# A change to a kernel

A Trainium2 kernel in raw Bass. Each change is traced through the code before it is run; then its result is given, and at the end why.

## The inputs

From the reference program:

~~~python
D_MODEL = 2048
BATCH = 1
SEQ = 256
DEPTH = 1
MEM_LEN = 256
NORM_EPS = 1e-6
DA_HEADS = 8
DA_QK_DIM = 64
DA_V_DIM = 2 * DA_QK_DIM
DA_WIDTH = DA_HEADS * DA_V_DIM
Q_BLOCK = 128
HG_HEADS = 8
HG_DK = 128
HG_DV = 128
HG_WIDTH = HG_HEADS * HG_DV
HG_CHUNK = 64
MIX_WIDTH = DA_WIDTH + HG_WIDTH
DA_Q_COLS = DA_HEADS * 2 * DA_QK_DIM
DA_K_COLS = DA_HEADS * 2 * DA_QK_DIM
DA_V_COLS = DA_WIDTH
HG_KEY_COLS = HG_HEADS * HG_DK
HG_VAL_COLS = HG_HEADS * HG_DV
IN_SIZES = (DA_Q_COLS, DA_K_COLS, DA_V_COLS, HG_KEY_COLS, HG_KEY_COLS, HG_VAL_COLS, HG_VAL_COLS)
IN_COLS = sum(IN_SIZES)
IN_SPLITS = tuple(int(v) for v in np.cumsum(IN_SIZES)[:-1])
REL_BUCKETS = 32
REL_MAX_DIST = 128
CX_HEADS = 4
CX_HEAD_DIM = 128
CX_WIDTH = CX_HEADS * CX_HEAD_DIM
FFN_HIDDEN = ((8 * D_MODEL // 3 + 255) // 256) * 256
POOL_WINDOWS = (2, 4, 8, 16)
POOL_GROUPS = 4
POOL_WIDTH = D_MODEL // 2
POOL_GROUP_DIM = POOL_WIDTH // POOL_GROUPS
GLA_HEADS = 4
GLA_KEY_DIM = D_MODEL // 2
def setup_inputs(seed=0):
    out = dict(first_inputs(seed))
    for name, value in second_inputs(seed + 1).items():
        if name != "x":
            out[name + "_2"] = value
    return out
def setup_inputs(seed=0):
    import zlib
    import numpy as np
    out = dict(_drawn_inputs(seed))
    spreads = {}
    factors = {'mix_post_g': 2.951,
     'cross_pre_g': 3.73,
     'cross_post_g': 10.401,
     'ffn_pre_g': 3.147,
     'ffn_post_g': 44.586,
     'da_subln_g': 3.522,
     'hg_onorm_g': 5.03,
     'b_gate_2': 11.634,
     'pool_scale_2': 125.068,
     'gla_norm_2': 154.625,
     'b_branch_gates_2': 64.0,
     'norm_ffn_post_2': 25.089,
     'norm_mix_pre_2': 4.238,
     'w_gate_up_2': 3.65,
     'norm_mix_post_2': 21.239}
    for name, (base, spread) in spreads.items():
        noise = np.random.default_rng([zlib.crc32(name.encode()), seed]).standard_normal(out[name].shape)
        drawn = base * np.exp(spread * noise) if base else spread * noise
        out[name] = __import__('jax').numpy.asarray(drawn.astype(out[name].dtype))
    for name, factor in factors.items():
        out[name] = (out[name] * factor).astype(out[name].dtype)
    return out
~~~

## The kernel

This version passes the check below. Parts that the changes do not touch are left out, as marked.

~~~python
from contextlib import ExitStack
import numpy as np
import concourse.bass as bass
from concourse import mybir
F32 = mybir.dt.float32
F32R = mybir.dt.float32r
U8 = mybir.dt.uint8
ACT = mybir.ActivationFunctionType
ALU = mybir.AluOpType
AXX = mybir.AxisListType.X
P = 128
D = 2048
T = 256
# ... lines 14 to 22 left out
NR, NH, LA = 4, 4, 3
# ... lines 24 to 45 left out
class Sides:
    def __init__(self, *tasks):
        self.live = [[next(t), n, t] for n, t in enumerate(tasks)]
    def behind(self, slot):
        while self.live:
            item = min(self.live, key=lambda i: i[:2])
            if item[0] > slot:
                return
            at = next(item[2], None)
            if at is None:
                self.live.remove(item)
            else:
                item[0] = at
def build(nc, A, out, scratch):
    ctx = ExitStack()
    with ctx:
        def sb(name, shape, dt=F32):
            return ctx.enter_context(nc.sbuf_tensor(name, shape, dt))
        def sem(name):
            return ctx.enter_context(nc.semaphore(name))
# ... lines 66 to 71 left out
        X = sb("X", [P, 2, D])
        AR = sb("AR", [P, 9 * 2048])
        SP4 = sb("SP4", [P, 1024])[:, :]
        EYE = sb("EYE", [P, 320])
# ... lines 76 to 78 left out
        SM = sb("SM", [P, 512])
        RR = sb("RR", [P, 1, T])
        NEG = sb("NEG", [P, 16])
        PS = ctx.enter_context(nc.psum_tensor("PS", [P, 8, 512], F32))
# ... lines 83 to 96 left out
        def two_parts(banks):
            both = PS[:, banks[0]:banks[1] + 1, :]
            return both[:, :, 0:T], both[:, :, T:2 * T]
        def in_pass(ap, p):
            return ap[:, 512 * p:512 * p + 512].rearrange("p (c t) -> p c t", t=T)
        slots, passes, unit, turns = [], {}, {}, [0]
        NORMED = ["q0", "cq", "Fg0", "K0", "Hg0"]
        THIRD = [("k0", 0), ("ckv1", 0), ("LR", 0)]
        w_in, w_in2 = A["w_in"][0], A["w_in_2"][0]
        def one_pass(name, w, k0, nk, c0, n, units):
            per = min(nk, 1024 // n)
            ids = []
# ... lines 109 to 156 left out
        for j in range(4):
            by_columns(f"ya{j}", A["w_branch_a_2"][0], 8, 512 * j, 2)
# ... lines 159 to 162 left out
        for j in range(4):
            by_columns(f"G1{j}", w_in2, 16, 9232 + 512 * j, 2)
        for j in range(4):
            by_columns(f"yb{j}", A["w_branch_b_2"][0], 16, 512 * j, 2)
# ... lines 167 to 173 stand in the diff
            return groups[name][-1]
        def tail_of(name):
            return [i for n in (("co2", "co3") if name == "co3" else (name,)) for i in groups[n]][-4:]
        def head_of(name):
            return [i for i in groups[name] if i not in tail_of(name)]
        on_pool = {i for n in ("cq", "co0", "co1", "Fg0", "Hg0") for i in groups[n][1:2]} | {first("K0")}
        pool_before = [sum(j in on_pool for j in range(i)) for i in range(len(slots) + 1)]
        s_eye, s_gains, s_load, s_memld = sem("eye_loaded"), sem("gains_loaded"), sem("setup_loaded"), sem("mem_loaded")
        s_x, s_xt, s_table = sem("x_loaded"), [sem(f"x_turned_loaded_{c}") for c in range(4)], sem("table_wanted")
        s_scr, s_hank, s_gb = sem("bias_rows_stored"), sem("bias_hankel_loaded"), sem("gain_rows_loaded")
        s_wp, s_gu, s_out = sem("w_pool_loaded"), sem("w_gate_up_loaded"), sem("out_stored")
        s_raw = [sem(f"raw_loaded_{r}") for r in range(NR)]
        s_hi, s_lo_v, s_lo_p = sem("high_made"), sem("low_made_by_vector"), sem("low_made_by_pool")
        s_slot, s_half = sem("slot_multiplied"), sem("first_half_multiplied")
        s_init = sem("pool_constants_set")
        s_low_sum = sem("low_sum_copied")
# ... lines 190 to 247 left out
        low_sum = {}
# ... lines 249 to 263 left out
        before = {}
# ... lines 265 to 279 left out
        SETUP = first("k0")
        HEAD = [first("q1") + 4 * h for h in range(4)] + [first("f0") + 3 * h for h in range(4)]
        MEMT = [HEAD[i // 2] + 1.5 + i % 2 for i in range(8)]
        FSIDE = [first("qh0"), first("qh1")]
        DA_NORM = [first("i1"), first("i1") + 3]
        HG_START = [first("f1") + 2, first("i0") - 0.5]
# ... lines 286 to 289 left out
        DECAY = first("K1")
# ... lines 291 to 320 left out
        HG_LEVELS = [[128, 64, 32, 16], [0, 1, 2, 4, 8]]
        hg_plan, hg_last, hg_done = [], [], []
        for x in range(4):
            j, part = x // 2, x % 2
            plan, at, done = level_plan(HG_LEVELS[part], HG_START[j] + (5, 0)[part], 6, 2, (0, 0, 0), hg_at)
# ... lines 326 to 328 left out
        HG_OUT = [max([first("g0")] + hg_last[2 * j:2 * j + 2]) + 1 for j in range(2)]
        HG_TURN = [max(HG_OUT[j] + 5, DA_OUT + 4 + 2 * j) for j in range(2)]
        gla_plan, gla_done = [], []
        for j in range(2):
            plan, at, done = level_plan([0, 1, 2, 4, 8, 16, 32, 64, 128], DECAY + (17, 25)[j], 8, 1, hg_done[j], gla_at)
# ... lines 334 to 338 left out
        XT, MT = [U(4, 2).rearrange("p (k t) -> p k t", t=T)] * 2
        ODA = U(3).rearrange("p (b h d) -> p b h d", b=2, h=8)
        KK, BB, QH, EE = U(4), U(5), U(6), U(7)
        GT, ATT, ATTX = U(1), U(0), SP4
# ... lines 343 to 363 left out
        def level_homes(x):
            j, part = x // 2, x % 2
            cs = slice(1024 * j, 1024 * j + 1024)
            return QH[:, cs], KK[:, cs], BB[:, cs], (EE, U(8))[part][:, cs], ATT[:, cs], ATTX[:, 512 * j:512 * j + 512]
        def gla_homes(j):
            cs = slice(1024 * j, 1024 * j + 1024)
# ... lines 370 to 383 left out
        X_HALF = [(half, b) for half in range(2) for b in range(2)]
# ... lines 385 to 387 left out
        def head_rows(n):
            cs = slice(1024 * (n % 2), 1024 * (n % 2) + 1024)
            return U((3, 4)[n // 2])[:, cs].rearrange("p (n d) -> p n d", d=P), U((1, 6)[n // 2])[:, cs]
        def head_ticks(n):
            at = DA_NORM[n] if n < 2 else HG_OUT[n - 2] + 1.5
            return [hg_at(at + d) for d in (0, 0.5, 1, 2.5)]
        def tensor(g):
            def mm(o, l, r, start, stop):
                return g.matmul(o, l, r, start=start, stop=stop, skip_group_check=True)
            def turn(o, i):
                return g.transpose(o, i, ident)
            def wait_low(i):
                if i in on_pool:
                    g.wait_ge(s_lo_p, pool_before[i + 1])
                else:
                    g.wait_ge(s_lo_v, i + 1 - pool_before[i + 1])
            def wait_unit(name, p=0):
                if name in norm_of and p == 0:
                    if name != "q0":
                        g.wait_ge(s_nlo, 8 * norm_of[name] + 2)
                elif (name, p) in before:
                    for s, v in free_of[before[name, p]]:
                        g.wait_ge(s, v)
                if (name, p) in AFTER_ROW:
                    g.wait_ge(s_rr, AFTER_ROW[name, p])
            def parts(i):
# ... lines 414 to 446 stand in the diff
                wait_unit(name)
                for i in groups[name]:
                    if i in tail:
                        break
                    wait_low(i)
                    hi, lo = parts(i)
                    for j in range(2):
                        if ready:
                            g.wait_ge(*ready(k))
                        end = i == last(name) and j == 1
                        for b in range(2):
                            o, bs = PS[:, banks[b], :], slice(b * P, b * P + P)
                            mm(o, L[:, k, bs], hi[:, j, :], k == 0, False)
                            mm(o, H[:, k, bs], lo[:, j, :], False, False)
                            t = mm(o, H[:, k, bs], hi[:, j, :], False, end)
# ... lines 462 to 464 left out
                    t.then_inc(s_slot, 1)
                    sides.behind(i)
                if tail:
                    for b in range(2):
                        o, bs = PS[:, banks[b], :], slice(b * P, b * P + P)
                        for n, i in enumerate(tail):
                            wait_low(i)
                            hi, lo = parts(i)
# ... lines 473 to 477 left out
                            if b:
                                t.then_inc(s_slot, 1)
                        if b == 0:
                            t.then_inc(s_vh, 1)
            def by_token_halves(name, H, L):
# ... lines 483 to 485 left out
                for i in head_of(name):
                    wait_low(i)
                    hi, lo = parts(i)
# ... lines 489 to 497 left out
                    t.then_inc(s_slot, 1)
                    sides.behind(i)
                for b in range(2):
                    c, bs = k, slice(b * P, b * P + P)
                    for n, i in enumerate(tail_of(name)):
# ... lines 503 to 509 left out
                        hi, lo = parts(i)
# ... lines 511 to 516 left out
                        if b:
                            t.then_inc(s_slot, 1)
                        elif i == last(group):
                            t.then_inc(s_half, 1)
            def norm(n):
                banks = NORM_BANKS[n]
                def turn_over(i, blk):
                    if blk == 0:
                        for name in NORM_AFTER[n]:
                            if banks[i] in unit[name, 0]:
                                g.wait_ge(*free_of[name, 0][unit[name, 0].index(banks[i])])
                    g.wait_ge(s_xv, 8 * (n - 1) + 4 * blk + i // 2 + 1)
                    for c in range(2):
                        cc = 2 * i + c
                        t = turn(PS[:, banks[i], c * T + blk * P:c * T + blk * P + P], X[:, blk, cc * P:cc * P + P])
                    if blk:
                        t.then_inc(s_tr, 1)
                for blk in range(2):
                    for i in range(8):
                        turn_over(i, blk)
# ... lines 537 to 544 stand in the diff
                turn(PS[:, bank, 0:P], w[:, 0, :])
                turn(PS[:, bank, P:T], w[:, 1, :]).then_inc(s_rtr, 1)
            def setup_task():
                yield SETUP + 2
                g.wait_ge(s_load, 80)
                mm(PS[0:8, 6, 0:384], setup[0:32, 768:776], setup[0:32, 0:384], True, True).then_inc(s_set_m, 1)
                yield SETUP + 14
                g.wait_ge(s_hank, 16)
                for c in range(2):
                    for b in range(2):
# ... lines 555 to 560 left out
                        mm(PS[:, 6 + b, :], flip, U(3)[:, 512 * j:512 * j + 512], True, True).then_inc(s_set_m, 1)
# ... lines 562 to 568 left out
            def head_task(h):
# ... lines 570 to 595 left out
                mm(PS[:, 7, 0:P], aT[:, T:384], V[:, 0, vs], False, True).then_inc(s_av, 1)
# ... lines 597 to 635 left out
            def hg_out_task(half):
                av = ATT.rearrange("p (h b t) -> p h b t", h=8, b=2)
                at = HG_OUT[half]
# ... lines 639 to 724 left out
            def gla_out_task():
                at = lambda h, s: ATT2[:, (2 * h + s) * P:(2 * h + s) * P + P]
# ... lines 727 to 730 left out
                for blk in range(2):
                    for h in range(4):
                        vs, o = slice(512 * h, 512 * h + 512), PS[:, 4 + h, :]
                        if blk == 0:
                            mm(o, at(h, 0), V2[:, 0, vs], True, True).then_inc(s_go, 1)
                        else:
# ... lines 737 to 741 left out
                            mm(o, AX2[:, h * P:h * P + P], V2[:, 0, vs], False, True).then_inc(s_go, 1)
# ... lines 743 to 754 left out
            sides = Sides(row_task(0), setup_task(), keys_task(), *[head_task(h) for h in range(8)],
# ... lines 756 to 758 left out
            def ffn(f):
                tag, inputs, (hidH, hidL) = "FH"[f], FFN_IN[f], FFN_HID[f]
                for p, (a, b) in enumerate(PARTS):
# ... lines 762 to 764 left out
                    for c in range(4):
                        if p == 2 and c == 3:
                            by_token_halves(f"{tag}o{p}_{c}", hidH, hidL)
# ... lines 768 to 774 stand in the diff
            by_feature("q1", A_HL)
            by_feature("k1", A_HL)
            by_token("v1", AH, AL)
# ... lines 778 to 813 left out
            wait_low(first("LR"))
            hi, lo = parts(first("LR"))
# ... lines 816 to 818 left out
            t.then_inc(s_slot, 1)
# ... lines 820 to 836 left out
        def scalar(g):
            made = [0]
            def act(o, i, f=ACT.Copy, scale=1.0, bias=0.0, accum=None):
                return g.activation(o, i, f, bias=bias, scale=scale, accum_out=accum)
            def upto(n):
                while made[0] <= min(n, len(slots) - 1):
                    i = made[0]
                    made[0] += 1
                    m = slots[i][1] * slots[i][2]
                    g.wait_ge(s_raw[i % NR], 16 * (i // NR + 1))
                    if i >= NH:
# ... lines 848 to 869 stand in the diff
                    sides.behind(i - 0.5)
                    sides.behind(i)
                upto(tail_of(name)[-1])
                half(0)
                upto(tail_of(name)[-1] + 1)
                half(1)
            def norm(n, H, next_slot):
                gain = ("cross_pre_g", "ffn_pre_g", "norm_mix_pre_2", "norm_ffn_pre_2")[n - 1]
                g.wait_ge(s_slot, last((None, "wo3", "cq", "Fu10", "yb3")[n]) + 1)
                for i in range(8):
                    if i == 2:
                        upto(next_slot + 1)
                    g.wait_ge(s_tr, 8 * (n - 1) + i + 1)
                    for c in range(2):
# ... lines 884 to 889 stand in the diff
                    for c in range(2):
# ... lines 891 to 897 stand in the diff
                    for b in range(2):
                        t = act(o[:, b, :], PS[:, banks[b], :], scale=row_col[n][:, b:b + 1])
# ... lines 900 to 906 stand in the diff
                    if 4 * n + q:
                        g.wait_ge(s_rsq, 4 * n + q)
                    if n == 0:
                        g.wait_ge(s_x, 16 * q + 16)
                    act(SP4, X[:, b, 1024 * half:1024 * half + 1024], ACT.Square,
                        accum=ss[:, b, half:half + 1]).then_inc(s_rsq, 1)
                yield at + (5, 4.5)[n == 0]
                g.wait_ge(s_rrs, n + 1)
                g.wait_ge(s_rsq, 4 * n + 4)
                act(SP4[:, 0:T].rearrange("p (b n) -> p b n", b=2),
                    row_col[n].unsqueeze(2).broadcast_to([P, 2, P])).then_inc(s_rw, 1)
                yield at + 6.5
# ... lines 919 to 924 left out
            def setup_task():
                yield SETUP + 3
# ... lines 927 to 973 left out
            def f_task(j):
                cs = slice(1024 * j, 1024 * j + 1024)
                yield FSIDE[j] + 1.5
                g.wait_ge(s_free_v, read_v[f"f{j}"])
                act(KK[:, cs], KK[:, cs], ACT.Sigmoid).then_inc(s_f_a, 1)
                yield FSIDE[j] + 4.5
                g.wait_ge(s_f_v, 8 * j + 5)
                act(BB[:, cs], BB[:, cs], ACT.Ln).then_inc(s_f_a, 1)
# ... lines 982 to 996 left out
            def da_out_task():
                for i in range(4):
                    yield DA_OUT + 1 + i
                    g.wait_ge(s_mxt, i + 1)
                    g.wait_ge(s_slot, last("g1") + 1)
# ... lines 1002 to 1025 left out
            def decay_task():
# ... lines 1027 to 1032 left out
                for j, at, f, scale, bias in ((0, 7, ACT.Exp, -1.0, 0.0), (1, 9, ACT.Exp, -1.0, 0.0),
                                              (0, 10, ACT.Ln, 1.0, 1.0), (1, 11, ACT.Ln, 1.0, 1.0)):
                    yield DECAY + at
                    hs = slice(1024 * j, 1024 * j + 1024)
                    g.wait_ge(s_z_a, 4 * j + 4 if f == ACT.Exp else 9 + j)
                    act(U(4)[:, hs], U(4)[:, hs], f, scale=scale, bias=bias).then_inc(s_z_a, 1)
# ... lines 1039 to 1066 left out
            sides = Sides(row_task(0), setup_task(), mem_task(), keys_task(), *[head_task(h) for h in range(8)], f_task(0), f_task(1),
# ... lines 1068 to 1073 left out
            def tokens(i, n, halves):
# ... lines 1075 to 1079 left out
                for c in range(2 if name == "co" else 3):
                    done = 8 * i + 2 * c
                    def evict(banks):
                        square(0, c, banks, done)
                        g.wait_ge(s_tmul, done + 1)
                        square(1, c, banks, done + 1)
                    through(f"{name}{c}", evict)
                def half(b):
                    if name == "co":
                        done = 8 * i + 4 + 2 * b
                        if b:
                            g.wait_ge(s_slot, last("co2") + 1)
# ... lines 1092 to 1096 left out
                    if b:
                        g.wait_ge(s_slot, last(f"{name}3") + 1)
# ... lines 1099 to 1102 left out
            def ffn(f):
# ... lines 1104 to 1112 left out
                for p, (a, b) in enumerate(PARTS):
                    for j in range(a, b):
# ... lines 1115 to 1117 left out
                        def up(banks):
                            g.wait_ge(s_glu, count + j + 1)
                            hl = slice(4 * (j - a), 4 * (j - a) + 4)
# ... lines 1121 to 1123 left out
                    for c in range(4):
                        cs = slice(512 * c, 512 * c + 512)
                        def copy(banks):
                            act(M23[:, :, cs], PS[:, banks[0]:banks[1] + 1, :]).then_inc(s_free_a, 1)
# ... lines 1128 to 1130 left out
                        def half(k):
                            square(k, 3)
                        if p == 2 and c == 3:
                            through_halves(f"{tag}o2_3", half)
# ... lines 1135 to 1144 stand in the diff
                def evict(banks):
                    g.wait_ge(s_hank, 16)
                    g.wait_ge(s_set_v, 11)
                    coled(V[:, :, 512 * j:512 * j + 512], 0)(banks)
                return evict
# ... lines 1150 to 1156 left out
            def i_home(j):
                def evict(banks):
                    g.wait_ge(s_oda, 8)
                    coled(VI[:, :, 512 * j:512 * j + 512], 0)(banks)
# ... lines 1161 to 1186 left out
            def low_rank(banks):
                act(GL, PS[0:16, banks[0], T:2 * T]).then_inc(s_low_sum, 1)
# ... lines 1189 to 1222 left out
            for j in range(4):
                for p, ids in enumerate(passes[f"yb{j}"]):
                    n = 2 * j + p
                    for i in ids:
                        upto(i + LA)
                        sides.behind(i - 0.5)
                        if i == ids[-1]:
                            g.wait_ge(s_slot, i + 1)
                            act(in_pass(SPARE, p), two_parts(unit[f"yb{j}", p])[1]).then_inc(s_low_sum, 1)
# ... lines 1232 to 1238 left out
        def vector(g):
# ... lines 1240 to 1252 left out
            def upto(n):
                while made[0] <= min(n, len(slots) - 1):
                    i = made[0]
                    made[0] += 1
                    if i in on_pool:
                        continue
                    m, h = slots[i][1] * slots[i][2], i % NH
# ... lines 1260 to 1277 stand in the diff
                    sides.behind(i - 0.5)
                    sides.behind(i)
                upto(tail_of(name)[-1])
                half(0)
                upto(tail_of(name)[-1] + 1)
                half(1)
            def norm(n, H, L, next_slot):
                gain = ("cross_pre_g", "ffn_pre_g", "norm_mix_pre_2", "norm_ffn_pre_2")[n - 1]
                for i in range(8):
                    if i == 2:
                        upto(next_slot + 1)
# ... lines 1289 to 1293 left out
            def first_norm():
                for i in range(8):
                    g.wait_ge(s_nhi, i + 1)
                    for c in range(2):
                        t = stt(AL[:, 2 * i + c, :], XT[:, 2 * i + c, :], gcol("mix_pre_g", 2 * i + c),
# ... lines 1299 to 1305 stand in the diff
                    to, r = in_pass(o, p), RR[:, 0:1, :].broadcast_to([P, 2, T])
                    g.wait_ge(s_low_sum, count)
                    step(tt(to, high, to, ALU.add))
                    g.wait_ge(s_rr, n + 1)
                    if k is None:
                        t = tt(to, to, r, ALU.mult)
                    else:
                        t = stt(to, to, k, r, ALU.mult, ALU.mult)
                    t.then_inc(s_free_v, 1)
                return evict
            def mean(o, i, n):
# ... lines 1317 to 1329 stand in the diff
                g.wait_ge(s_load, 80)
                g.tensor_copy(MASK[:, :, :].rearrange("p a b -> p (a b)"), U(8)[:, 0:1024]).then_inc(s_set_v, 1)
                tt(lam[:, :, 0, :], lam[:, :, 0, :], lam[:, :, 1, :], ALU.mult).then_inc(s_set_v, 1)
# ... lines 1333 to 1336 left out
                yield SETUP + 3
                g.wait_ge(s_set_m, 1)
                tt(setup[0:8, 384:768], PS[0:8, 6, 0:384], setup[0:8, 384:768], ALU.add).then_inc(s_set_v, 1)
                yield SETUP + 4
# ... lines 1341 to 1364 left out
            def keys_task():
# ... lines 1366 to 1368 left out
                for p in range(2):
                    tt(in_pass(KT, p), in_pass(KT, p), RR[:, 0:1, :].broadcast_to([P, 2, T]), ALU.mult).then_inc(s_kt, 1)
# ... lines 1371 to 1398 left out
            def f_task(j):
                cs = slice(1024 * j, 1024 * j + 1024)
# ... lines 1401 to 1403 left out
                for h in range(4):
                    hs, c = slice(1024 * j + T * h, 1024 * j + T * h + T), 4 * j + h
                    ts(KK[:, hs], KK[:, hs], oml[:, c:c + 1], lb[:, c:c + 1], ALU.mult, ALU.add).then_inc(s_f_v, 1)
                g.wait_ge(s_f_v, 8 * j + 4)
                g.tensor_scalar(BB[:, cs], KK[:, cs], 2.0 ** -62, None, ALU.max).then_inc(s_f_v, 1)
                yield FSIDE[j] + 4.5
                g.wait_ge(s_f_v, 8 * j + 5)
                ts(KK[:, cs], KK[:, cs], -1.0, 1.0, ALU.mult, ALU.add).then_inc(s_f_v, 1)
                yield FSIDE[j] + 6
                g.wait_ge(s_f_a, 2 * j + 2)
                g.wait_ge(s_init, 3)
                for h in range(2):
                    hs = slice(1024 * j + 512 * h, 1024 * j + 512 * h + 512)
                    g.tensor_tensor_scan(BB[:, hs], SM[:, :], BB[:, hs], 0.0, ALU.mult, ALU.add).then_inc(s_f_v, 1)
# ... lines 1418 to 1462 left out
            def head_norm_task(n):
                O, junk = head_rows(n)
                ss, r = stat(f"head_ssq{n}", 8), stat(f"head_scale{n}", 8)
                at = head_ticks(n)
# ... lines 1467 to 1517 left out
            def decay_task():
# ... lines 1519 to 1524 left out
                for j in range(2):
                    yield DECAY + 13 + 2 * j
                    hs = slice(1024 * j, 1024 * j + 1024)
# ... lines 1528 to 1530 left out
                    for k in range(2):
                        ks = slice(1024 * j + 512 * k, 1024 * j + 512 * k + 512)
                        g.tensor_tensor_scan(G2[:, ks], SM[:, :], G2[:, ks], 0.0, ALU.mult, ALU.add).then_inc(s_z_v, 1)
            def pool_task():
                src, done = by_head(PP), 0
                for w in range(4):
                    sh, full = 2 ** w, 4 - w
                    for n in range(full):
# ... lines 1539 to 1544 left out
                        cs = slice(2 * w + 2 * n, 2 * w + 2 * n + 2)
# ... lines 1546 to 1604 left out
            sides = Sides(row_task(0), q0_task(), setup_task(), mem_task(), keys_task(), *[head_task(h) for h in range(8)], f_task(0),
# ... lines 1606 to 1628 left out
            def tokens(i, n, halves):
                name, ssq = TOKENS[i], tok_ssq(i)
                def gain(b, c, banks):
                    cs = slice(512 * c, 512 * c + 512)
                    tt(M23[:, b, cs], PS[:, banks[b], :], GB[:, 0, cs], ALU.mult).then_inc(s_tmul, 1)
                for c in range(2 if name == "co" else 3):
                    def evict(banks, p, low):
                        g.wait_ge(s_gb, (16, 32, 64)[i])
                        gain(1, c, banks)
                        g.wait_ge(s_tsq, 8 * i + 2 * c + 1)
                        gain(0, c, banks)
# ... lines 1640 to 1658 left out
            def ffn(f):
# ... lines 1660 to 1662 left out
                for p, (a, b) in enumerate(PARTS):
# ... lines 1664 to 1678 left out
                    for c in range(4):
                        cs = slice(512 * c, 512 * c + 512)
# ... lines 1681 to 1696 left out
                        def half(k):
                            if k:
                                g.wait_ge(s_slot, last(f"{tag}o2_3") + 1)
# ... lines 1700 to 1707 left out
                            tt(LAST[k], M23[:, k, cs], GB[:, 0, cs], ALU.mult).then_inc(s_flast, 1)
# ... lines 1709 to 1729 left out
            def keys(banks, p, low):
                g.wait_ge(s_low_sum, low)
                tt(in_pass(KT, p), two_parts(banks)[0], in_pass(KT, p), ALU.add).then_inc(s_free_v, 1)
# ... lines 1733 to 1746 left out
            def low_rank(banks, p, low):
                g.wait_ge(s_low_sum, low)
# ... lines 1749 to 1759 left out
            for j in range(4):
                def gated(banks, p, low):
                    z, y = in_pass(T0[:, 1024 * j:1024 * j + 1024], p), in_pass(SPARE, p)
                    g.wait_ge(s_low_sum, low)
# ... lines 1764 to 1776 left out
            for j in range(4):
                def mixed(banks, p, low):
                    y = in_pass(SPARE, p)
                    z, hl = in_pass(G1[:, 1024 * j:1024 * j + 1024], p), slice(4 * j + 2 * p, 4 * j + 2 * p + 2)
                    g.wait_ge(s_low_sum, low)
# ... lines 1782 to 1785 left out
                    tt(z, z, in_pass(T0[:, 1024 * j:1024 * j + 1024], p), ALU.add).then_inc(s_yba, 1)
# ... lines 1787 to 1792 left out
        def gpsimd(g):
            made = [0]
            def upto(n):
                while made[0] <= min(n, len(slots) - 1):
                    i = made[0]
                    made[0] += 1
                    if i not in on_pool:
                        continue
                    m, h = slots[i][1] * slots[i][2], i % NH
                    g.wait_ge(s_hi, i + 1)
                    if i == first("K0"):
                        g.wait_ge(s_xv, 8 * 2 + 8)
                    g.tensor_tensor(RL[:, h, 0:m], RAW[:, i % NR, 0:m], RH[:, h, 0:m].bitcast(F32),
                                    ALU.subtract).then_inc(s_lo_p, 1)
            def through(*names):
                for name in names:
                    for i in groups[name]:
                        upto(i + LA)
                        if slots[i][2] > 16:
                            sides.behind(i - 0.5)
                        sides.behind(i)
            def through_halves(name, half):
                for i in head_of(name):
                    upto(i + LA)
                    sides.behind(i - 0.5)
                    sides.behind(i)
                upto(tail_of(name)[-1])
                half(0)
                half(1)
                upto(tail_of(name)[-1] + 2)
# ... lines 1823 to 1829 stand in the diff
                yield SETUP + 3
                g.wait_ge(s_set_v, 5)
                g.dma_start(scratch, setup[0:8, 384:768]).then_inc(s_scr, 16)
                yield SETUP + 5
# ... lines 1834 to 1836 left out
            def mem_task():
                yield SETUP + 11.5
                g.wait_ge(s_mem_v, 1)
                power(stat("mem_scale", 2), stat("mem_mean", 2), 2).then_inc(s_mem_p, 1)
            def zero_task(n, at, home):
                yield at
                g.wait_ge(s_init, 3)
# ... lines 1844 to 1847 left out
                g.memset(home, 0.0).then_inc(s_att0, 1)
# ... lines 1849 to 1857 left out
            def gain_rows(name):
                g.dma_start(U(8), A[name].broadcast_to([P, D])).then_inc(s_gb, 16)
            def weights_task():
                yield first("K0") + 5
                g.dma_start(GU, A["w_gate_up_2"][0]).then_inc(s_gu, 16)
                yield first("Q0")
                g.wait_ge(s_flast, 2)
                g.dma_start(WP, A["w_pool_2"][0].rearrange("g (k p) n -> p g k n", p=P)).then_inc(s_wp, 16)
            def pool_task():
                src, done = by_head(PP), 0
                for w in range(4):
                    sh, full = 2 ** w, 4 - w
                    for n in range(full):
# ... lines 1871 to 1876 left out
                        cs = slice(2 * w + 2 * n, 2 * w + 2 * n + 2)
# ... lines 1878 to 1884 left out
            sides = Sides(row_task(0), setup_task(), mem_task(), zero_task(0, HEAD[7] + 1, ATT),
# ... lines 1886 to 1903 left out
            g.memset(NEG[:, :], -0.5).then_inc(s_init, 1)
            g.memset(SM[:, :], 1.0).then_inc(s_init, 1)
            g.wait_ge(s_init, 2)
            g.memset(SM[:, :].rearrange("p (a b) -> p a b", b=64)[:, :, 0:1], 0.0).then_inc(s_init, 1)
# ... lines 1908 to 1929 left out
        def sync(g):
            xv = A["x"][0].rearrange("(b p) d -> p b d", p=P)
            xt = A["x_turned"].rearrange("p (k t) -> p k t", t=T)
            mv = A["mem"][0].rearrange("(b p) d -> p b d", p=P)
# ... lines 1934 to 1950 stand in the diff
                    g.wait_ge(s_nlo, 8)
                    g.dma_start(setup[0:32, 0:384], A["c_hot"]).then_inc(s_load, 16)
                    g.dma_start(setup[0:8, 384:768], A["c_dead"]).then_inc(s_load, 16)
                    g.dma_start(setup[0:32, 768:776], A["rel_bias"]).then_inc(s_load, 16)
                    g.dma_start(setup[:, 776:1032], A["lambdas"].broadcast_to([P, 256])).then_inc(s_load, 16)
                    g.dma_start(U(8)[:, 0:1024], A["c_mask"]).then_inc(s_load, 16)
                if i in (12, 14, 16, 18):
                    b, hs = i // 16, slice(512 * (i % 4), 512 * (i % 4) + 1024)
                    g.dma_start(MEM[:, b, hs], mv[:, b, hs]).then_inc(s_memld, 16)
# ... lines 1960 to 1963 left out
            for b in range(2):
                for c in range(4):
                    cs = slice(512 * c, 512 * c + 512)
                    g.wait_ge(s_xv, 8 * 4 + 4 * b + c + 1)
                    g.dma_start(ov[:, b, cs], X[:, b, cs]).then_inc(s_out, 16)
# ... lines 1969 to 1988 left out
def kernel(**inputs):
# ... lines 1990 to 2003 left out
    A = {n: nc.dram_tensor("in_" + n, a.shape, mybir.dt.from_np(a.dtype), kind="ExternalInput").ap()
# ... lines 2005 to 2010 left out
~~~

## The check

Each version is built for the chip and then run in the instruction-level simulator with its race detector on. The run must end, and the outputs must be finite and agree with the reference within bounds. A version can fail by a data race, a semaphore race, a deadlock, NaN or inf, wrong values, a read of memory that it has not written, or a refusal by the build. The simulator fills memory that was never written with NaN and refuses most reads of bytes that still belong to an earlier tile.

## Change 1, to the kernel above

~~~diff
--- before.py
+++ after.py
@@ -167,7 +167,12 @@
         for j in range(4):
             by_tokens(f"W{j}", A["w_out_2"][0], 0, 16, 512 * j, 2)
         ffn_groups("H", A["w_ffn_gate_2"][0], A["w_ffn_up_2"][0], A["w_ffn_down_2"][0])
-        groups = {n: [i for ids in passes[n] for i in ids] for n in passes}
+        for n in range(4):
+            slots.insert(2 * n + 1, slots.pop(4 + n))
+        passes["q0"] = [[0, 2, 4, 6], [1, 3, 5, 7]]
+        groups = {n: sorted(i for ids in passes[n] for i in ids) for n in passes}
+        def in_order(name):
+            return sorted((i, p) for p, ids in enumerate(passes[name]) for i in ids)
         def first(name):
             return groups[name][0]
         def last(name):
@@ -414,33 +419,32 @@
                 _, per, w = slots[i]
                 return [R[:, i % NH, 0:per * w].rearrange("p (k n) -> p k n", k=per) for R in (RH, RL)]
             def by_feature(name, HL, ready=None):
-                for p, ids in enumerate(passes[name]):
-                    banks, k = unit[name, p], 0
-                    wait_unit(name, p)
-                    for i in ids:
-                        hi, lo = parts(i)
-                        turned = (i - ids[0]) % 2 == 1 and i > 3
-                        for high in (not turned, turned):
-                            if high:
-                                g.wait_ge(s_hi, i + 1)
-                            else:
-                                wait_low(i)
-                            for j in range(4):
-                                if ready and p == 0:
-                                    g.wait_ge(*ready(k + j))
-                                for c in range(2):
-                                    cs = slice(c * P, c * P + P)
-                                    if high:
-                                        t = mm(PS[:, banks[c], :], hi[:, j, cs],
-                                               HL[:, k + j, :, :].rearrange("p h t -> p (h t)"), k + j == 0, False)
-                                    else:
-                                        t = mm(PS[:, banks[c], 0:T], lo[:, j, cs], HL[:, k + j, 0, :], False, False)
-                            if high == turned:
-                                t.then_inc(s_slot, 1)
-                                sides.behind(i)
-                            else:
-                                sides.behind(i - 0.5)
-                        k += 4
+                for i, p in in_order(name):
+                    banks, k = unit[name, p], 4 * passes[name][p].index(i)
+                    if k == 0:
+                        wait_unit(name, p)
+                    hi, lo = parts(i)
+                    turned = (i - first(name)) % 2 == 1 and i > 3
+                    for high in (not turned, turned):
+                        if high:
+                            g.wait_ge(s_hi, i + 1)
+                        else:
+                            wait_low(i)
+                        for j in range(4):
+                            if ready and p == 0:
+                                g.wait_ge(*ready(k + j))
+                            for c in range(2):
+                                cs = slice(c * P, c * P + P)
+                                if high:
+                                    t = mm(PS[:, banks[c], :], hi[:, j, cs],
+                                           HL[:, k + j, :, :].rearrange("p h t -> p (h t)"), k + j == 0, False)
+                                else:
+                                    t = mm(PS[:, banks[c], 0:T], lo[:, j, cs], HL[:, k + j, 0, :], False, False)
+                        if high == turned:
+                            t.then_inc(s_slot, 1)
+                            sides.behind(i)
+                        else:
+                            sides.behind(i - 0.5)
             def by_token(name, H, L, ready=None):
                 banks, k = unit[name, 0], 0
                 tail = groups[name][-2:] if name == "ckv1" else []
@@ -537,8 +541,10 @@
             def normed(n):
                 return lambda k: (s_nlo, 8 * n + k // 2 + 1)
             def row_task(n):
-                yield first(NORMED[n]) + (6.5, 8.5)[n == 0]
+                yield first(NORMED[n]) + (6.5, 9.5)[n == 0]
                 bank = ROW_BANK[n]
+                if n == 0:
+                    g.wait_ge(s_eye, 16)
                 g.wait_ge(s_nlo, 8 * n + 8)
                 g.wait_ge(s_rw, n + 1)
                 w = SP4[:, 0:T].rearrange("p (b n) -> p b n", b=2)
@@ -768,7 +774,9 @@
                         else:
                             by_token(f"{tag}o{p}_{c}", hidH, hidL,
                                      (lambda k: (s_hlo, 11 * f + a + k // 4 + 1)) if c == 0 else None)
-            g.wait_ge(s_eye, 16)
+            g.wait_ge(s_init, 3)
+            for n in (512, 512, 256):
+                mm(PS[:, 7, 0:n], SM[:, 0:P], SM[:, 0:n], True, True)
             by_feature("q0", A_HL, normed(0))
             by_feature("k0", A_HL)
             by_token("v0", AH, AL)
@@ -848,22 +856,21 @@
                         g.wait_ge(s_slot, i - NH + 1)
                     act(RH[:, i % NH, 0:m], RAW[:, i % NR, 0:m]).then_inc(s_hi, 1)
             def through(name, evict=None, home=None, guard=(), early=None):
-                for p, ids in enumerate(passes[name]):
-                    for i in ids:
-                        upto(i + LA)
-                        if slots[i][2] > 16:
-                            sides.behind(i - 0.5)
-                        if i == ids[-1]:
-                            if early:
-                                early(unit[name, p])
-                            g.wait_ge(s_slot, i + 1)
-                            if home is not None:
-                                for s, v in guard:
-                                    g.wait_ge(s, v)
-                                act(in_pass(home, p), two_parts(unit[name, p])[1]).then_inc(s_low_sum, 1)
-                        if evict and i == last(name):
-                            evict(unit[name, 0])
-                        sides.behind(i)
+                for i, p in in_order(name):
+                    upto(i + LA)
+                    if slots[i][2] > 16:
+                        sides.behind(i - 0.5)
+                    if i == passes[name][p][-1]:
+                        if early:
+                            early(unit[name, p])
+                        g.wait_ge(s_slot, i + 1)
+                        if home is not None:
+                            for s, v in guard:
+                                g.wait_ge(s, v)
+                            act(in_pass(home, p), two_parts(unit[name, p])[1]).then_inc(s_low_sum, 1)
+                    if evict and i == last(name):
+                        evict(unit[name, 0])
+                    sides.behind(i)
             def through_halves(name, half):
                 for i in head_of(name):
                     upto(i + LA)
@@ -884,6 +891,7 @@
                         t = act(H[:, 2 * i + c, :], PS[:, NORM_BANKS[n][i], c * T:c * T + T], scale=gcol(gain, 2 * i + c))
                     t.then_inc(s_nhi, 1)
             def first_norm():
+                upto(0)
                 g.wait_ge(s_gains, 16)
                 for i in range(8):
                     g.wait_ge(s_xt[i // 2], 16)
@@ -891,7 +899,7 @@
                         t = act(AH[:, 2 * i + c, :], XT[:, 2 * i + c, :], scale=gcol("mix_pre_g", 2 * i + c))
                     t.then_inc(s_nhi, 1)
                     if i % 2 and i < 7:
-                        upto(i // 2)
+                        upto(i)
             def coled(o, n):
                 def evict(banks):
                     g.wait_ge(s_rrs, n + 1)
@@ -900,7 +908,7 @@
                     t.then_inc(s_free_a, 1)
                 return evict
             def row_task(n):
-                at = first(NORMED[n]) + (0, 2)[n == 0]
+                at = first(NORMED[n]) + (0, 3)[n == 0]
                 ss = stat(f"row_ssq{n}", 4).rearrange("p (b h) -> p b h", b=2)
                 for q, (half, b) in enumerate(X_HALF):
                     yield at + (0, 1, 2, 2.5)[q]
@@ -1135,10 +1143,10 @@
                         else:
                             through(f"{tag}o{p}_{c}", (copy, None, squares)[p])
             g.dma_start(GC[:, :], A["gains"]).then_inc(s_gains, 16)
-            g.dma_start(EYE[:, :], A["c_eye"]).then_inc(s_eye, 16)
             g.wait_ge(s_init, 1)
             act(stat("table", 1), NEG[:, 0:1]).then_inc(s_table, 1)
             first_norm()
+            g.dma_start(EYE[:, :], A["c_eye"]).then_inc(s_eye, 16)
             through("q0", None, U(0)[:, 0:1024])
             through("k0", None, U(1)[:, 0:1024])
             def v_home(j):
@@ -1260,18 +1268,17 @@
                     g.wait_ge(s_hi, i + 1)
                     tt(RL[:, h, 0:m], RAW[:, i % NR, 0:m], RH[:, h, 0:m].bitcast(F32), ALU.subtract).then_inc(s_lo_v, 1)
             def through(name, evict=None):
-                for p, ids in enumerate(passes[name]):
-                    for i in ids:
-                        upto(i + LA)
-                        if slots[i][2] > 16:
-                            sides.behind(i - 0.5)
-                        if evict and name in NORMED and i == last(name):
-                            g.wait_ge(s_slot, passes[name][0][-1] + 1)
-                            evict(unit[name, 0], 0, low_sum[name, 0])
-                        if evict and i == ids[-1] and (p or name not in NORMED):
-                            g.wait_ge(s_slot, i + 1)
-                            evict(unit[name, p], p, low_sum.get((name, p)))
-                        sides.behind(i)
+                for i, p in in_order(name):
+                    upto(i + LA)
+                    if slots[i][2] > 16:
+                        sides.behind(i - 0.5)
+                    if evict and name in NORMED and i == last(name):
+                        g.wait_ge(s_slot, passes[name][0][-1] + 1)
+                        evict(unit[name, 0], 0, low_sum[name, 0])
+                    if evict and i == passes[name][p][-1] and (p or name not in NORMED):
+                        g.wait_ge(s_slot, i + 1)
+                        evict(unit[name, p], p, low_sum.get((name, p)))
+                    sides.behind(i)
             def through_halves(name, half):
                 for i in head_of(name):
                     upto(i + LA)
@@ -1299,7 +1306,7 @@
                                 AH[:, 2 * i + c, :].bitcast(F32), ALU.mult, ALU.subtract)
                     t.then_inc(s_nlo, 1)
                     if i % 2 and i < 7:
-                        upto(i // 2)
+                        upto(i)
             def rowed(o, n, k=None):
                 def evict(banks, p, count):
                     high = two_parts(banks)[0]
@@ -1317,13 +1324,13 @@
                 return ts(o, i, 1.0 / n, EPS, ALU.mult, ALU.add)
             def row_task(n):
                 ss, total = stat(f"row_ssq{n}", 4).rearrange("p (b h) -> p b h", b=2), stat(f"row_sum{n}", 2)
-                yield first(NORMED[n]) + (3.5, 5.5)[n == 0]
+                yield first(NORMED[n]) + (3.5, 6.5)[n == 0]
                 g.wait_ge(s_rsq, 4 * n + 4)
                 step(red(total, ss, ALU.add))
                 mean(stat(f"row_mean{n}", 2), total, D).then_inc(s_rsum, 1)
             def q0_task():
                 for p in range(2):
-                    yield SETUP + 0.5 + p
+                    yield SETUP + 1.5 + p
                     rowed(U(0)[:, 0:1024], 0, 0.125)(unit["q0", p], p, low_sum["q0", p])
             def setup_task():
                 yield SETUP + 2
@@ -1823,7 +1830,7 @@
             def power(o, i, k):
                 return g.tensor_tensor(o, i, NEG[:, 0:k], ALU.pow)
             def row_task(n):
-                yield first(NORMED[n]) + (4, 6)[n == 0]
+                yield first(NORMED[n]) + (4, 7)[n == 0]
                 g.wait_ge(s_rsum, n + 1)
                 power(row_col[n], stat(f"row_mean{n}", 2), 2).then_inc(s_rrs, 1)
             def setup_task():
@@ -1934,17 +1941,17 @@
             mt = A["mem_turned"].rearrange("p (k t) -> p k t", t=T)
             ov = out[0].rearrange("(b p) d -> p b d", p=P)
             for i, (src, per, w) in enumerate(slots):
-                if i < 4:
-                    ks = slice(4 * i, 4 * i + 4)
-                    g.dma_start(XT[:, ks, :], xt[:, ks, :]).then_inc(s_xt[i], 16)
                 if i >= NR:
                     if i - NR in on_pool:
                         g.wait_ge(s_lo_p, pool_before[i - NR + 1])
                     else:
                         g.wait_ge(s_lo_v, i - NR + 1 - pool_before[i - NR + 1])
                 g.dma_start(RAW[:, i % NR, 0:per * w].rearrange("p (k n) -> p k n", k=per), src).then_inc(s_raw[i % NR], 16)
-                if 4 <= i < 8:
-                    half, b = X_HALF[i - 4]
+                if i in (0, 1, 3, 5):
+                    c = (i + 1) // 2
+                    g.dma_start(XT[:, 4 * c:4 * c + 4, :], xt[:, 4 * c:4 * c + 4, :]).then_inc(s_xt[c], 16)
+                if 6 <= i < 10:
+                    half, b = X_HALF[i - 6]
                     hs = slice(1024 * half, 1024 * half + 1024)
                     g.dma_start(X[:, b, hs], xv[:, b, hs]).then_inc(s_x, 16)
                 if i == 10:
~~~

### Trace

1. The hunks, in order.
   - Slot list: q0's eight slots are interleaved, `passes["q0"]` is rewritten, `groups` is sorted, `in_order` is added.
   - `by_feature`: walks `in_order` instead of pass by pass.
   - Tensor `row_task(0)`: 8.5 becomes 9.5 and gains the `s_eye` wait.
   - Tensor start: the `s_eye` wait gives way to `s_init` 3 and three matmuls from SM into PSUM bank 7.
   - Scalar and vector `through`: `in_order`.
   - Both `first_norm`s: `upto(i)` for `upto(i // 2)`; scalar also gains `upto(0)`.
   - Row and q0 ticks move later by one. The EYE DMA moves after `first_norm()`.
   - Sync: XT loads follow slots 0, 1, 3, 5; X loads follow slots 6 to 9.

2. Slot permutation. Name the q0 slots a0..a3, b0..b3. `slots.insert(2 * n + 1, slots.pop(4 + n))`: n=0 gives a0 b0 a1 a2 a3 b1 b2 b3; n=1 pops b1 at 5 and puts it at 3; n=2 pops b2 at 6 and puts it at 5; n=3 leaves b3 at 7. The result a0 b0 a1 b1 a2 b2 a3 b3 matches `[[0, 2, 4, 6], [1, 3, 5, 7]]`. `on_pool`, `pool_before` and `first("k0")` = 8 are computed afterwards.

3. `by_feature` for q0. Trips: (0,p0,k0), (1,p1,k0), (2,p0,k4), ..., (7,p1,k12). Does any group begin low first, so that the later `k + j == 0` start clears a partial sum? `turned` needs `i > 3`, so slots 0 and 1 go high first; 5 and 7 are turned at k=8 and 12. For other names parity is now taken from `first(name)`; the column passes shown have 16 or 8 K tiles at 4 per slot, so 4 or 2 slots, and parity agrees with the old `ids[0]`.

4. Two groups are now open together. The Trainium skill says a `first_mm` clears its own bank × quadrants only, so sharing would lose sums. Do q0's two units share banks? In the old code `q0_task` evicts pass 0's high half at `SETUP + 0.5`, after all eight slots, while pass 1 had been accumulated; correct values required disjoint units. That holds here too.

5. Ready waits. `if ready and p == 0` skips pass 1. Slot 1 reads k 0..3, already covered by slot 0's wait for `s_nlo` 2; slot 7 reads k 12..15, covered by slot 6's wait for 8. Tensor issues in order, so every b slot follows its a slot. Closed.

6. Start-up cycle test. Sync issues RAW0, XT0, RAW1, XT1, RAW2, RAW3, XT2; then RAW4 waits `s_lo_v` 1 and RAW5 waits 2, then XT3. Scalar: `upto(0)`, H for i=0,1 from XT0, `upto(1)`. Vector: nlo 1, 2, then lows 0 and 1. So RAW4 and RAW5 are released without XT3. At i=3 both engines reach slot 3 with XT1.
   At i=5 scalar's `upto(5)` reuses RH 0 and 1 and needs `s_slot` 1 and 2. Slots 0 and 1 need highs 0,1, lows 0,1 and nlo 2, all earlier. Vector's slots 4 and 5 then follow. XT3 is issued after RAW5, so i=6 and 7 proceed. No cycle.

7. Row chain. Scalar ticks are now 3, 4, 5, 5.5 with `s_x` 16, 32, 48, 64. The X loads follow RAW6..9, which need lows 3, 4, 5, 6. Vector has made six lows within `first_norm`, so none depends on scalar passing the row task. Vector's 6.5 runs at its slot 7 after `upto(10)`; scalar made high 10 at its own slot 7. Pool's 7 follows on `s_rsum`. Scalar's 7.5 runs at slot 8 after `upto(11)`. Tensor's 9.5 runs in slot 10 after the high half, needing high 10 and `s_rw`. Scalar's and vector's 9.5 run at slot 10 after `upto(13)`, needing `s_slot` 10, which tensor reaches before its row step. Closed without a cycle.

8. Counts. Does the delayed q0 eviction swap order with k0's on `s_free_v`? Pass 0 is at 9.5 and pass 1 at 10.5. k0's pass 0 ends at slot 11, and `sides.behind(i - 0.5)` at slot 11 runs 10.5 before that eviction. The order q0, q0, k0 is kept. Scalar's low copies for q0 fall at slots 6 and 7, pass 0 then pass 1, as `low_sum` counted. The `free_of` construction is left out, but these orders are the old ones.

9. Does anything freed later block? k0's pass 1 starts at slot 12 and could wait for q0's pass 0. Vector gives that at its slot 10, which needs only slots up to 9 multiplied and `s_rr`. Pass 1's eviction now follows setup's tick 10, whose wait `s_load` 80 is fed by sync after `s_nlo` 8 at i=10. No loop back.

10. EYE. The first printed Tensor reader is `turn` in `row_task(0)` at 9.5; setup's first matmul at 10 uses no EYE, and flip comes later on the same queue. The new `s_eye` wait precedes `turn`. The scalar queue issues the DMA after `first_norm`, which needs no EYE.

11. Warm-up matmuls. SM is [P,512], F32; lhsT is 128×128 and rhs at most 512 wide, within one bank (512 fp32 = 2 KiB). SM is completely written under `s_init` 3: the second memset at 2, the zero columns at 3. Could a reader collide in bank 7? No engine reads it before a later Tensor result is signalled, and Tensor's matmuls complete in program order as the Trainium skill states. Later groups there start afresh, so the ones leave nothing behind.

12. Row bank against setup's bank 6 at tick 10: both gaps are on the Tensor queue with no `s_rr` wait printed, and the relative order of row and setup steps is the same (9.5 before 10). `ROW_BANK` is left out; the shift alone adds no new pair.

13. XT and X buffers: scalar waits per-quarter `s_xt[i // 2]`, written by c = 0, 1, 1+1, 3 from i = 0, 1, 3, 5, that is (i+1)//2 = 0, 1, 2, 3. All quarters are loaded, each under its own semaphore. X halves use i-6 = 0..3.

14. Weighing: no fault was found. The riskiest new access is the reuse of RH slots 4 and 5 inside `first_norm`, closed by slots 0 and 1 needing only `s_nlo` 2. The forecast is that the version passes; left-out bank tables are the residual risk.

Verdict before the run: it passes the check (chance of passing: 85 in 100).

### Result

The version failed with a semaphore race.

~~~text
SemaphoreRace: Activation (I-2062) waits for semaphore $104 x_loaded >= 16, which can be met by SP (I-66) (incremented it to 16) and also by SP (I-75) (incremented it to 64): on hardware the wait may pass after either.
~~~

## Trying a fix

Activation's wait for `x_loaded >= 16` is the scalar row task's `g.wait_ge(s_x, 16 * q + 16)` at q=0. I-66 is the first X load (to 16), I-75 the fourth (to 64): three SP instructions per slot fit i=6 and i=9. The loads share `s_x`, and sync waits for none of them. RAW9 needs only low 5, which `upto(i)` now makes inside `first_norm`; the scalar wait comes later, at tick 3. So the fourth increment is ordered after neither the wait nor the first increment. Previously the last X load needed low 3, made after vector's `first_norm`, which likely hid this. Step 7 checked progress, not increment order. A repair can order each later load after the earlier increments. A wait in sync does so for all four thresholds and keeps the totals left-out readers may use.

~~~diff
--- before.py
+++ after.py
@@ -1953,4 +1953,6 @@
                 if 6 <= i < 10:
                     half, b = X_HALF[i - 6]
+                    if i > 6:
+                        g.wait_ge(s_x, 16 * (i - 6))
                     hs = slice(1024 * half, 1024 * half + 1024)
                     g.dma_start(X[:, b, hs], xv[:, b, hs]).then_inc(s_x, 16)
~~~

Loads at slots 7, 8 and 9 are issued only after `s_x` reaches 16, 32 and 48, so each threshold has one load that can meet it. The final count stays 64. Sync waits only for its own issued loads, whose completion needs no other engine, so no cycle arises. Later raw loads shift in time but keep their semaphores. The remaining risk is a second ordering fault, or a left-out bank table, that this race hid. Chance of passing: 82 in 100.

The patched version passed the check.

The run confirms that ordering the X loads closes the race, though the patched version was not run on a chip. The patch cures the fault but adds more order than needed: X loads no longer overlap, and RAW8 also waits for the first. The guess about low 3 is wrong: Vector makes low 3 at its slot 0 without any step of Scalar's row task, so that wait does not order the last X load after Scalar's wait. The waits for RAW5 to RAW8 likely gave the cover. The loads on `s_memld` share one count; their readers are left out.

## Why change 1 failed

A threshold on a shared count names one load only if every later increment is ordered after the wait, or after the increments that the wait counted, or if the earlier load is already known complete by another wait.

Before the change, X load q followed RAW 4+q. Scalar ran `upto(i + LA)` before ticks 2, 3, 4 and 4.5, so it had already waited for RAW5, 6, 7 and 8, each issued after the X load concerned. The change moves the X loads by two slots but the ticks by one: Scalar now waits for RAW6 to RAW9, each issued before its X load. That the checker credits the older order is likely, not shown.

A chip is exposed too. The Trainium skill's DMA page says that in-flight DMAs sharing a semaphore can fill the count early and leave stale data. A strongly ordered increment lands after earlier writes of its engine, which likely made the older arrangement sound if its RAW loads used all 16 engines.

The trace in hindsight. Step 13 went wrong by omission. It noted that each XT quarter is loaded "under its own semaphore" and then passed X with "X halves use i-6 = 0..3", without asking whether X had its own semaphores. Step 7 listed "`s_x` 16, 32, 48, 64" and tested only for a cycle. It assumed that a count of 16 means the first load.

Comparing shifts would have exposed the lost cover. `4 <= i < 8` became `6 <= i < 10`, while `(0, 2)[n == 0]` became `(0, 3)[n == 0]`, with `LA` unchanged.

Step 14 therefore named the wrong access as riskiest. The SM, RH and deadlock checks were not contradicted: the patched version passed with those parts of the change in place.

To carry over. When DMAs that share a counting semaphore are moved against their waits, check for each threshold that the earlier load is already known complete by another wait, or that the later load's increment is ordered after the wait or after the increments that the wait counted. Moving loads and consumer by different numbers of slots can remove that cover.
